# A change to a kernel

A Trainium2 kernel in raw Bass. Each change is traced through the code before it is run; then its result is given, and at the end why.

## The inputs

From the reference program:

~~~python
D_MODEL = 1024
BATCH = 1
SEQ = 512
DEPTH = 2
DEC_BATCH = 1
DEC_SEQ = 64
PAST_LEN = 512
CHUNK = 64
N_A_LAYERS = DEPTH // 2
N_B_LAYERS = DEPTH - N_A_LAYERS
M_HEADS = 8
M_DV = D_MODEL // M_HEADS
M_DK = M_DV // 2
M_IN = 2 * M_HEADS * M_DK + 2 * D_MODEL + 2 * M_HEADS
A_HEADS = 8
A_DH = D_MODEL // (2 * A_HEADS)
N_BUCKETS = 32
MAX_DISTANCE = 128
Q_BLOCK = 128
D_FF = -(-8 * D_MODEL // (3 * 256)) * 256
EPS = 1e-6
NEG_BIG = -1e30
kernel_name = 'yoco_mlstm_diffattn_stream_step'
_drawn_inputs = setup_inputs
def setup_inputs(seed: int = 0) -> dict:
    key = jax.random.key(seed)
    ks = jax.random.split(key, 40)
    def nrm(k, shape, scale):
        return jax.random.normal(k, shape, jnp.float32) * scale
    def gain(k, shape):
        return 1.0 + nrm(k, shape, 0.02)
    fan = D_MODEL ** -0.5
    b_in = nrm(ks[12], (N_A_LAYERS, M_HEADS), 0.1)
    b_f = jnp.linspace(3.0, 6.0, M_HEADS, dtype=jnp.float32)[None, :] + nrm(ks[13], (N_A_LAYERS, M_HEADS), 0.1)
    return {
        'x_prompt': nrm(ks[0], (BATCH, SEQ, D_MODEL), 1.0),
        'x_sample': nrm(ks[1], (DEC_BATCH, DEC_SEQ, D_MODEL), 1.0),
        'c_prompt': nrm(ks[2], (BATCH, D_MODEL), 1.0),
        'c_sample': nrm(ks[3], (DEC_BATCH, D_MODEL), 1.0),
        'state_mlstm_C': nrm(ks[4], (N_A_LAYERS, DEC_BATCH, M_HEADS, M_DK, M_DV), 0.1),
        'state_mlstm_n': nrm(ks[5], (N_A_LAYERS, DEC_BATCH, M_HEADS, M_DK), 0.1),
        'state_mlstm_m': jax.random.uniform(ks[6], (N_A_LAYERS, DEC_BATCH, M_HEADS), jnp.float32, 0.0, 2.0),
        'cache_k': nrm(ks[7], (DEC_BATCH, PAST_LEN, A_HEADS, 2, A_DH), 1.0),
        'cache_v': nrm(ks[8], (DEC_BATCH, PAST_LEN, A_HEADS, 2 * A_DH), 1.0),
        'ada_w': nrm(ks[9], (DEPTH, D_MODEL, 6 * D_MODEL), 0.5 * fan),
        'ada_b': nrm(ks[10], (DEPTH, 6 * D_MODEL), 0.02),
        'norm_g': gain(ks[11], (DEPTH, 2, D_MODEL)),
        'mlstm_w_in': nrm(ks[14], (N_A_LAYERS, D_MODEL, M_IN), fan),
        'mlstm_b_gates': jnp.concatenate([b_in, b_f], axis=-1),
        'mlstm_head_g': gain(ks[15], (N_A_LAYERS, M_HEADS, M_DV)),
        'mlstm_w_out': nrm(ks[16], (N_A_LAYERS, D_MODEL, D_MODEL), fan),
        'kv_norm_g': gain(ks[17], (D_MODEL,)),
        'w_k': nrm(ks[18], (D_MODEL, D_MODEL), fan),
        'w_v': nrm(ks[19], (D_MODEL, D_MODEL), fan),
        'k_norm_g': gain(ks[20], (A_DH,)),
        'attn_w_q': nrm(ks[21], (N_B_LAYERS, D_MODEL, D_MODEL), fan),
        'q_norm_g': gain(ks[22], (N_B_LAYERS, A_DH)),
        'attn_lambda': nrm(ks[23], (N_B_LAYERS, 4, A_DH), 0.1),
        'attn_head_g': gain(ks[24], (N_B_LAYERS, 2 * A_DH)),
        'attn_w_o': nrm(ks[25], (N_B_LAYERS, D_MODEL, D_MODEL), fan),
        'rel_bias': nrm(ks[26], (N_BUCKETS, A_HEADS), 0.5),
        'ffn_w_gate': nrm(ks[27], (DEPTH, D_MODEL, D_FF), fan),
        'ffn_w_up': nrm(ks[28], (DEPTH, D_MODEL, D_FF), fan),
        'ffn_w_down': nrm(ks[29], (DEPTH, D_FF, D_MODEL), D_FF ** -0.5),
    }
def setup_inputs(seed=0):
    import zlib
    import numpy as np
    out = dict(_drawn_inputs(seed))
    spreads = {}
    factors = {'mlstm_head_g': 8.0,
     'kv_norm_g': 2.85,
     'k_norm_g': 2.943,
     'q_norm_g': 8.0,
     'attn_head_g': 99.202,
     'cache_v': 35.438}
    for name, (base, spread) in spreads.items():
        noise = np.random.default_rng([zlib.crc32(name.encode()), seed]).standard_normal(out[name].shape)
        drawn = base * np.exp(spread * noise) if base else spread * noise
        out[name] = __import__('jax').numpy.asarray(drawn.astype(out[name].dtype))
    for name, factor in factors.items():
        out[name] = (out[name] * factor).astype(out[name].dtype)
    return out
~~~

## The kernel

This version passes the check below. Parts that the changes do not touch are left out, as marked.

~~~python
import math
from contextlib import ExitStack
import numpy as np
import concourse.bass as bass
from concourse import mybir
F32 = mybir.dt.float32
F32R = mybir.dt.float32r
ALU = mybir.AluOpType
ACT = mybir.ActivationFunctionType
AX = mybir.AxisListType
P = 128
D = 1024
KT = D // P
TP, TS = 512, 64
T = TP + TS
HT = T // 2
PH = TP - HT
TW = T + 2
TT = 5
H = 8
DK = 64
F = 2816
FT = F // P
FH = FT // 2
PAST = 512
EPS = 1e-6
NEG = -1e30
LINE = 704
# ... lines 29 to 31 left out
FFN_HALF = 2 * FH + KT
U_AK = U_FFN0 + 2 * FFN_HALF
U_AV, U_AQ, U_AO = U_AK + 8, U_AK + 16, U_AK + 24
# ... lines 35 to 43 left out
ADA_QUADS = 48
C_ID, C_MEAN, C_BLK, C_HEAD, C_OHC, C_CAUSAL, C_SEL2, C_ONE = 0, 128, 256, 384, 512, 576, 704, 768
NCONST = 776
# ... lines 47 to 53 stand in the diff
SPLIT3 = ((0, 0), (0, 1), (1, 0))
class Steps:
    def __init__(self, eng, sem):
        self.eng, self.sem, self.n, self.turns = eng, sem, 0, 0
# ... lines 58 to 60 left out
    def wait(self, but=0):
        self.eng.wait_ge(self.sem, self.turns + (self.n - but))
def loop(eng, count, body, steps=None, per_turn=0):
    if count == 1:
        body(0)
        return
    start = steps.n if steps else 0
    with eng.Fori(0, count) as i:
        if steps:
            steps.turns = i * per_turn
        body(i)
    if steps:
        assert steps.n - start == per_turn, (steps.n - start, per_turn)
        steps.n, steps.turns = start + per_turn * count, 0
def build(nc, x_in, cond, consts, small, oh_line, table, w_stream, w_down, ada_w, c0n_in, kcache, vcache,
          line_dram, y_out, cp_out, cs_out, m_out, k_out, vp_out, vs_out):
    with ExitStack() as ctx:
        sem = lambda name: ctx.enter_context(nc.semaphore(name))
        psum = ctx.enter_context(nc.psum_tensor("psum", [P, 8, 512], F32))
        base = -(-nc.sbuf_base // 32) * 32
        top = [base]
        def at(name, shape, offset, dt=F32):
            return nc.alloc_sbuf_tensor_at(name, shape, dt, offset=offset)
        def new(name, shape, dt=F32):
            off = top[0]
            top[0] += -(-int(np.prod(shape[1:])) * 4 // 32) * 32
            return at(name, shape, off, dt)
        half_act = KT * TW * 4
        arena = top[0]
        top[0] += 2 * FH * T * 4
        buf_at = [top[0], top[0] + 2 * half_act]
# ... lines 92 to 94 left out
        w_parts = [[new(f"w_{part}{s}", [P, FH, P], F32R) for part in ("hi", "lo")] for s in range(2)]
        raw_at = arena + 2 * FH * T * 4 + 4 * half_act + KT * T * 4
        tail_at = [raw_at + (n * FH + KT) * P * 4 for n in range(6)]
        ring_at = top[0]
        ada_ring = new("ada_ring", [P, 2, KT, P])
        cst = new("cst", [P, NCONST])
        sml = new("sml", [P, NSMALL])
        mod = new("mod", [P, 12 * KT, 2])
        gain = new("gain", [P, 4, KT, 2])
        rstd = new("rstd", [P, T])
        tmp = new("tmp", [P, 6, T])
# ... lines 106 to 118 left out
        off = buf_at[1] + half_act + LINE * 4 + 32
# ... lines 120 to 123 left out
        off = arena
# ... lines 125 to 131 left out
        c_sb = [at(f"c_sb{n}", [P, 2, 129], tail_at[n]) for n in range(3)]
        cs_sb = [at(f"cs_sb{n}", [P, 2, 129], tail_at[4 + n]) for n in range(2)]
        hid = [at(f"hid_{part}", [P, FH, T], arena + i * FH * T * 4, F32R) for i, part in enumerate(("hi", "lo"))]
        kt_sb = at("kt_sb", [P, H, T], arena)
        v_sb = at("v_sb", [P, TT, D], arena + H * T * 4)
# ... lines 137 to 152 stand in the diff
        cs_tiles = [cst[:, C_HEAD:C_HEAD + P].rearrange("p (k c) -> p k c", c=32),
                    cst[:, C_MEAN + 32:C_MEAN + P].rearrange("p (k c) -> p k c", c=32),
                    cs_last[:, :].unsqueeze(1)]
        cs_col = lambda k: cs_tiles[0][:, k, :] if k < 4 else cs_tiles[1][:, k - 4, :] if k < 7 else cs_last[:, :]
        mean_sq = cst[:, C_MEAN:C_MEAN + 1].broadcast_to([P, P])
# ... lines 158 to 171 left out
        hi_split, lo_split = sem("hi_split"), sem("lo_split")
        unit_done = sem("unit_done")
        evac = [sem(f"evac{s}") for s in range(2)]
        v_tail = sem("v_tail")
        sq_ready, acc_done, ms_ready, ms_read, y0_ready, rstd_ready = (
            sem(n) for n in ("sq_ready", "acc_done", "ms_ready", "ms_read", "y0_ready", "rstd_ready"))
        hi_ready = [sem(f"hi_ready{a}") for a in range(7)]
        lo_ready = [sem(f"lo_ready{a}") for a in range(7)]
# ... lines 180 to 193 left out
        den_read, ssq_ready, z_ready, fy_ready, f_ready, hn_act, hn_dve, turned, vn_ready = (
            sem(n) for n in ("den_read", "ssq_ready", "z_ready", "fy_ready", "f_ready", "hn_act", "hn_dve", "turned", "vn_ready"))
        ksq_ready, kms_ready, ky_ready, kz_ready, k_ready = (
# ... lines 197 to 202 stand in the diff
            sem(n) for n in ("sc_mm", "scored", "exped", "weighted", "at_mm", "at_ready", "av_done"))
        o_out, osq_ready, oms_ready, oz_ready, oy_ready, ov_ready = (
            sem(n) for n in ("o_out", "osq_ready", "oms_ready", "oz_ready", "oy_ready", "ov_ready"))
# ... lines 206 to 225 left out
        EPSC = tiny[:, 170:171]
        qgs, ahg = tiny[:, 168:169], tiny[:, 169:170]
        shift_sb = tiny[:, 172:176].rearrange("p (s g) -> p s g", g=2)
# ... lines 229 to 235 left out
        def wait_evac(eng, u0, i=0):
            if u0 // 2 > 0:
                eng.wait_ge(evac[u0 % 2], i + u0 // 2)
# ... lines 239 to 241 left out
        def _(sp):
            def load_unit(u0, i=0):
                src, blocks = (w_down, FH) if is_down(u0) else (w_stream, KT)
                if u0 >= 2:
                    sp.wait_ge(lo_split, i * 2 + (u0 - 1))
                sp.dma_start(raw[:, u0 % 2, 0:blocks * P], src[i * 2 + stream_index(u0)]).then_inc(raw_in[u0 % 2], 16)
# ... lines 248 to 294 left out
            def load_rows(h):
                if h == 0:
                    sp.wait_ge(rows_stored, 32)
                    sp.wait_ge(line_stored, 16)
                    sp.dma_start(m_out, row(R_MU, TP - 1)).then_inc(m_stored, 16)
                a, p = h % 2, h // 2
                sp.dma_start(dec[:, h, 0:T], line_dram[h, 1:2, 0:T].broadcast_to([P, T])).then_inc(rows_in[h // 4], 16)
                sp.dma_start(qw[a * DK:(a + 1) * DK, p, P:T], line_dram[h, 2:3, P:T].broadcast_to([DK, T - P])).then_inc(rows_in[h // 4], 16)
# ... lines 303 to 335 left out
            for u in range(85, 93):
                load_unit(u)
                spread_line(8 + u - 85)
            def load_head(h):
# ... lines 340 to 348 stand in the diff
                for c in range(2):
                    sp.dma_start(bias_s[c * TS:(c + 1) * TS, s],
# ... lines 351 to 362 stand in the diff
                load_pairs(U_FFN1 + hf * FFN_HALF + 2 * FH, KT // 2)
        @block.gpsimd
        def _(pool):
            steps = Steps(pool, pool_step)
            def split_unit(u0, i=0, parts=None):
                s, n = u0 % 2, (FH if is_down(u0) else KT)
                src = raw[:, s, 0:n * P]
                hi, lo = ((parts or w_parts[s])[part][:, 0:n].rearrange("p k c -> p (k c)") for part in range(2))
                pool.wait_ge(raw_in[s], i * 16 + 16 * (u0 // 2 + 1))
                if u0 >= 2 and parts is None:
                    pool.wait_ge(unit_done, i * 2 + (u0 - 1))
                separate(pool)
                pool.tensor_scalar(hi, src, 1.0, 0.0, ALU.mult, ALU.add).then_inc(hi_split, 1)
                pool.wait_ge(hi_split, i * 2 + (u0 + 1))
                pool.tensor_tensor(lo, src, hi.bitcast(F32), ALU.subtract).then_inc(lo_split, 1)
# ... lines 378 to 387 left out
            pool.memset(c0n[:, :, :, :], 0.0).then_inc(c_zero, 1)
            split_unit(0)
            split_unit(1)
# ... lines 391 to 408 stand in the diff
                    steps.wait()
                    steps(pool.tensor_scalar(t, t, -0.5, 1.5, ALU.mult, ALU.add))
# ... lines 411 to 417 stand in the diff
                split_pairs(U_FFN1 + hf * FFN_HALF, FH)
                split_pairs(U_FFN1 + hf * FFN_HALF + 2 * FH, KT // 2)
        @block.tensor
        def _(pe):
            mm = pe.matmul
            def project(u0, i, parts, nk=KT, shift=0, ready=None, bank=None, k0=0, k1=None, weights=None):
                s = u0 % 2
                weights = weights or w_parts[s]
                b = 2 * s if bank is None else bank
                if k0 == 0:
                    pe.wait_ge(lo_split, i * 2 + (u0 + 1))
                    wait_evac(pe, u0, i)
                for k in range(k0, nk if k1 is None else k1):
                    if ready:
                        pe.wait_ge(ready[0], ready[1] + k)
                    for n, (wp, ap) in enumerate(SPLIT3):
                        for half in range(2):
                            n_cols = HT + 2 * (half and shift)
                            last = mm(psum[:, b + half, 0:n_cols], weights[wp][:, k, :],
                                      parts[ap][:, k, half * HT:half * HT + n_cols],
                                      start=(k == 0 and n == 0), stop=(k == nk - 1 and n == 2))
                if k1 is None:
                    last.then_inc(unit_done, 1)
# ... lines 441 to 446 left out
            def modulate(p):
                for half in range(2):
                    pe.wait_ge(ada_in[half], 16 * (p + 1))
# ... lines 450 to 454 left out
            def project_values(u0, a, tails, ada0=None, between=None):
                parts = act[BUF[a]]
                for nh in range(2):
                    for kp in range(4):
                        u = u0 + 4 * nh + kp
                        s = u % 2
                        pe.wait_ge(lo_split, u + 1)
# ... lines 462 to 619 left out
            def ffn(u0, a, norm, hid0, quads=False):
                for hf in range(2):
                    f = u0 + hf * FFN_HALF
                    project(f, 0, act[BUF[a]], shift=1, ready=(lo_ready[a], 2) if hf == 0 else None)
                    if hf == 0:
                        if norm == N_FFN0:
                            pe.wait_ge(vn_ready, H)
                        else:
                            pe.wait_ge(oz_ready, H)
                            pe.wait_ge(oy_ready, H)
# ... lines 630 to 654 left out
            def head_sums(c0, i=0):
                pe.wait_ge(ksq_ready, i * 2 + (c0 + 1))
                if c0 > 0:
                    pe.wait_ge(ky_ready, i * 2 + c0)
                    pe.wait_ge(kz_ready, i * 2 + c0)
                else:
                    pe.wait_ge(rstd_ready, 3)
                for half in range(2):
                    last = mm(psum[:, 6 + half, 0:HT], cst[:, C_BLK:C_BLK + P], ksq[:, half * HT:(half + 1) * HT],
                              start=True, stop=True)
                last.then_inc(kms_ready, 1)
            def att_scores(g):
                h, qt = divmod(g, 5)
                if qt == 0:
                    pe.wait_ge(stream_in[h % 2], 80 * (h // 2 + 1))
# ... lines 670 to 688 stand in the diff
                last.then_inc(sc_mm, 1)
            project(U_AK, 0, act[1], ready=(lo_ready[A_KV], 1))
            pe.wait_ge(ms_read, 2)
# ... lines 692 to 700 left out
            def key_pair(i):
                project(U_AK + 2, i, act[1])
                head_sums(1, i)
                project(U_AK + 3, i, act[1])
                head_sums(2, i)
            loop(pe, 3, key_pair)
            pe.wait_ge(rcol_ready, 1)
# ... lines 708 to 729 stand in the diff
                        last = pe.transpose(psum[:, 4, kt * P:(kt + 1) * P], p[:, kt * P:(kt + 1) * P], ident)
                else:
                    for kt in range(5):
                        n = P if kt < 4 else TS
                        last = mm(psum[0:n, 4, kt * DK:(kt + 1) * DK], p[:, kt * P:kt * P + n], selr[:, h % 2, :],
                                  start=True, stop=True)
                last.then_inc(at_mm, 1)
            def att_values(g):
                h, qt = divmod(g, 5)
# ... lines 739 to 746 stand in the diff
                                  atr[:, g % 2, kt * P:(kt + 1) * P], start=(kt == 0), stop=(kt == qt))
                else:
# ... lines 749 to 794 stand in the diff
        def _(sa):
            steps = Steps(sa, act_step)
            af = sa.activation
            grp = ((0, 0, TP), (1, TP, T))
# ... lines 799 to 806 left out
            def norm_guess(n):
                sa.wait_ge(ms_read, n + 1 + (n > N_KV))
                af(rstd[:, :], tmp[:, 2, :], ACT.Abs_reciprocal_sqrt).then_inc(y0_ready, 1)
            def shift_hi(a, c):
                af(act[BUF[a]][0][:, :, T:TW], mod[:, c * KT:(c + 1) * KT, :], ACT.Copy).then_inc(hi_ready[a], 1)
            def scaled_hi(a, scale, m0, i=0):
# ... lines 813 to 815 left out
                last.then_inc(hi_ready[a], 1)
# ... lines 817 to 821 left out
            for tile, k0, k1 in ((cs_tiles[0], 0, 4), (cs_tiles[1], 4, 7), (cs_tiles[2], 7, 8)):
                af(tile[:, :, 0:2], cs_in[:, k0:k1, :], ACT.Silu).then_inc(silu_ready, 1)
# ... lines 824 to 829 left out
            for m in range(KT):
# ... lines 831 to 836 left out
                af(act[0][0][:, m, 0:T], xr[:, m, :], ACT.Copy).then_inc(hi_ready[A_IN], 1)
            sa.wait_ge(unit_done, 1)
            af(as2(row(R_IG)), psum[0:H, 0:2, 0:HT], ACT.Identity, bias=sml[0:H, S_BG:S_BG + 1])
            af(as2(row(R_F)), psum[32:32 + H, 0:2, 0:HT], ACT.Identity,
               bias=sml[32:32 + H, S_BG:S_BG + 1]).then_inc(evac[0], 1)
# ... lines 842 to 939 left out
            def hidden(c0, u0):
                def tile(i, first=False):
# ... lines 942 to 949 left out
                    af(hid[0][:, i, :], tmp[:, 5, :], ACT.Copy).then_inc(hhi_ready, 1)
# ... lines 951 to 957 left out
            sa.wait_ge(unit_done, U_FFN0 + FFN_HALF)
# ... lines 959 to 962 left out
            def kq_square(c, u):
                s = u % 2
                kq = kf[:, c % 2, :]
                sa.wait_ge(evac[s], u // 2 + 1)
                if c >= H:
                    for g, c0, c1 in grp:
                        steps(af(kq[:, c0:c1], kq[:, c0:c1], ACT.Identity, bias=shift_sb[:, c % 2, g:g + 1]))
                    steps.wait()
                if c >= 1:
                    sa.wait_ge(kms_ready, c)
                af(ksq[:, :], kq, ACT.Square).then_inc(ksq_ready, 1)
            def kq_guess(c):
                sa.wait_ge(kz_ready, c + 1)
                af(tmp[:, 3, :], tmp[:, 2, :], ACT.Abs_reciprocal_sqrt).then_inc(ky_ready, 1)
# ... lines 977 to 983 left out
            def att_values_out(nh):
                sa.wait_ge(unit_done, U_AV + 4 * nh + 4)
                for tt in (0, 1, 4):
                    r = slice(0, P) if tt < 4 else slice(TS, P)
                    n = P if tt < 4 else TS
                    last = af(v_sb[0:n, tt, 512 * nh:512 * nh + 512], psum[r, tt, :], ACT.Copy, scale=rcol[r, tt:tt + 1])
                    if tt == 1:
                        last.then_inc(evac[0], 2)
                last.then_inc(v_tail, 1)
            sa.wait_ge(rcol_ready, 1)
# ... lines 994 to 1012 stand in the diff
                sa.wait_ge(scored, g + 1)
                if qt < 4:
                    for c in range(2):
                        q = p[:, c * 512:c * 512 + (qt + 1) * P]
# ... lines 1017 to 1020 left out
            def att_by_key(g):
                qt = g % 5
                sa.wait_ge(at_mm, g + 1)
                if g >= 2:
                    sa.wait_ge(av_done, g - 1)
                n = (qt + 1) * P if qt < 4 else 4 * DK
                last = af(atr[:, g % 2, 0:n], psum[:, 4, 0:n], ACT.Copy)
# ... lines 1028 to 1071 stand in the diff
            feed(U_AO, N_FFN1, [(A_FFN1, gain_of(3))])
            norm_guess(N_FFN1)
            sa.wait_ge(kv_stored, 48)
            hidden(2 * FH, U_FFN1)
            sa.wait_ge(unit_done, U_FFN1 + FFN_HALF)
            hidden(3 * FH, U_FFN1 + FFN_HALF)
            d = U_FFN1 + FFN_HALF + 2 * FH
            for m in range(KT):
                sa.wait_ge(evac[(d + m) % 2], (d + m) // 2 + 1)
# ... lines 1081 to 1085 left out
        def _(ve):
# ... lines 1087 to 1089 left out
            tt_, ts_, stt = ve.tensor_tensor, ve.tensor_scalar, ve.scalar_tensor_tensor
# ... lines 1091 to 1094 left out
            def modulation(n0, n1, done, norm=None):
# ... lines 1096 to 1099 left out
                steps.wait()
                last = tt_(mod[:, n0:n1, :], by_unit(cols)[:, :, 0:2],
                           sml[:, S_ADAB + 2 * n0:S_ADAB + 2 * n1].rearrange("p (m g) -> p m g", g=2), ALU.add)
                if norm:
                    steps(last)
                    steps.wait()
# ... lines 1106 to 1108 left out
            def modulation_four(q, i=0):
# ... lines 1110 to 1113 left out
                tt_(mod[:, bass.ds(i * 4 + n0, 4), :], by_unit(quad_cols)[:, :, 0:2],
                    sml[:, bass.ds(i * 8 + (S_ADAB + 2 * n0), 8)].rearrange("p (m g) -> p m g", g=2), ALU.add).then_inc(quad_mod, 1)
# ... lines 1116 to 1347 left out
            def core_state(p):
                ve.wait_ge(state_mm, p + 1)
                halves2 = [(a, slice(a * DK, (a + 1) * DK)) for a in range(2)]
                add = lambda j: psum[:, 3, TS + 129 * j:TS + 129 * j + 129] if j < 3 else psum[:, 4, P:P + 129]
# ... lines 1352 to 1390 left out
            ve.wait_ge(lo_ready[A_HN], H)
# ... lines 1392 to 1410 left out
            def kq_raw(c, u):
                s = u % 2
                ve.wait_ge(unit_done, u + 1)
                if c >= 2:
                    ve.wait_ge(k_ready, c - 1)
                if c >= H:
                    ve.tensor_copy(shift_sb[:, c % 2, :], psum[:, 2 * s + 1, HT:HT + 2])
                tt_(as2(kf[:, c % 2, :]), halves(2 * s), as2(rstd[:, :]), ALU.mult).then_inc(evac[s], 1)
            def kq_mean(c):
                ve.wait_ge(kms_ready, c + 1)
                if c >= 1:
                    ve.wait_ge(k_ready, c)
                ts_(as2(tmp[:, 2, :]), halves(6), EPS, None, ALU.add).then_inc(kz_ready, 1)
            def kq_finish(c):
                ve.wait_ge(kz_ready, c + 1)
# ... lines 1426 to 1436 stand in the diff
                    ve.wait_ge(mask_ready, h + 1)
                if g >= 3:
                    ve.wait_ge(at_mm, g - 2)
                if qt < 4:
                    nk = (qt + 1) * P
                    for c in range(2):
                        steps(ve.tensor_tensor_reduce(p[:, c * 512:c * 512 + nk], psum[:, b + c, 0:nk],
                                                      bias_p[h % 2][:, 512 - nk:512], 1.0, -3e38, ALU.add, ALU.max,
                                                      mx[:, g % 3, c:c + 1]))
                    n = 2
                else:
                    steps(ve.tensor_tensor_reduce(as2(p[:, 0:T]), halves(b), as2(bias_s[:, h % 2, :]), 1.0, -3e38,
                                                  ALU.add, ALU.max, mx[:, g % 3, 0:1]))
                    n = 1
                steps.wait()
                ts_(nmx[:, g % 3, 0:n], mx[:, g % 3, 0:n], -1.0, None, ALU.mult).then_inc(scored, 1)
# ... lines 1453 to 1455 left out
            ts_(zcol, psum[:, 4, 0:TT], EPS, None, ALU.add).then_inc(ms_read, 1)
# ... lines 1457 to 1464 left out
            for nh in range(2):
                ve.wait_ge(unit_done, U_AV + 4 * nh + 4)
                for tt in (2, 3):
                    last = ts_(v_sb[:, tt, 512 * nh:512 * nh + 512], psum[:, tt, :], rcol[:, tt:tt + 1], None, ALU.mult)
# ... lines 1469 to 1484 stand in the diff
                ve.wait_ge(exped, g + 1)
                n = 2 if qt < 4 else 1
                steps(ve.reciprocal(r[:, 0:n], den[:, g % 3, 0:n]))
                steps.wait()
                if qt < 4:
                    nk = (qt + 1) * P
                    steps(ts_(p[:, 512:512 + nk], p[:, 512:512 + nk], r[:, 1:2], LAMC, ALU.mult, ALU.mult))
                    steps.wait()
                    stt(out=p[:, 0:nk], in0=p[:, 0:nk], scalar=r[:, 0:1], in1=p[:, 512:512 + nk],
                        op0=ALU.mult, op1=ALU.add).then_inc(weighted, 1)
                else:
# ... lines 1496 to 1519 stand in the diff
            acc_clear(4)
            residual(U_AO, LAYER + GATE_A, N_FFN1, [(A_FFN1, gain_of(3))])
            norm_rstd(N_FFN1)
# ... lines 1523 to 1552 left out
def _small(i):
# ... lines 1554 to 1557 left out
    s[:, S_KG] = np.tile(i["k_norm_g"], 2)
# ... lines 1559 to 1617 left out
~~~

## The check

Each version is built for the chip and then run in the instruction-level simulator with its race detector on. The run must end, and the outputs must be finite and agree with the reference within bounds. A version can fail by a data race, a semaphore race, a deadlock, NaN or inf, wrong values, a read of memory that it has not written, or a refusal by the build. The simulator fills memory that was never written with NaN and refuses most reads of bytes that still belong to an earlier tile. The race detector takes semaphore waits and drains, with what follows from them, as order. Queue order serves between TensorE's matmuls and transposes, except in the row-tile case below; on another engine it does not order a compute instruction's write after an earlier compute instruction's read, whatever the distance. It also counts as data races, when nothing orders them, two engines on one PSUM bank and 32-partition quadrant, reads included; two matmuls from different row tiles of one tiling mode into one bank and quadrant; and two Pool instructions in which different Q7 cores both read or both write the same 16 partitions, the cores being counted from each operand's start partition. A wait on an engine's compute instruction covers its earlier compute instructions. Most reads of SBUF or PSUM bytes last written under another tensor's name are refused, padding included.

## Change 1, to the kernel above

~~~diff
--- before.py
+++ after.py
@@ -47,7 +47,7 @@
 S_NG, S_KVG, S_MHG, S_KG, S_QG, S_AHG, S_BG, S_M0, S_LAM, S_ADAB = 0, 64, 80, 88, 89, 90, 91, 92, 93, 349
 NSMALL = S_ADAB + 192
 A_IN, A_HN, A_FFN0, A_KV, A_Q, A_O, A_FFN1 = range(7)
-BUF = [0, 1, 0, 1, 0, 1, 0]
+BUF = [0, 1, 0, 1, 0, 0, 1]
 SHIFT = [0, 0, 1, 0, 1, 0, 1]
 N_IN, N_FFN0, N_KV, N_FFN1 = range(4)
 GATE_A, SH_B, GATE_B, LAYER = 2, 3, 5, 6
@@ -137,16 +137,18 @@
         qn_off = arena + (H * T + TT * D) * 4
         kf = at("kf", [P, 2, T], qn_off)
         ksq = at("ksq", [P, T], qn_off + 8 * T)
-        q_sb = at("q_sb", [P, H, TW], buf_at[1])
-        o0 = buf_at[0]
+        o1 = buf_at[1]
         assert qn_off - arena + 12 * T + 8 * T <= 2 * FH * T * 4
         bias_s = at("bias_s", [P, 2, T], qn_off + 12 * T)
-        bias_p = [at(f"bias_p{s}", [P, 512], off) for s, off in enumerate((ring_at, o0))]
-        kc_sb = [at(f"kc_sb{s}", [P, PAST], off + 2048) for s, off in enumerate((ring_at, o0))]
-        vc_sb = [at(f"vc_sb{s}", [P, 4, P], off + 4096) for s, off in enumerate((ring_at, o0))]
-        sc = at("sc", [P, 3, 1024], o0 + 16896)
-        atr = at("atr", [P, 2, 512], o0 + 29184)
-        selr = at("selr", [P, 2, DK], o0 + 33280)
+        bias_p = [at(f"bias_p{s}", [P, 512], off) for s, off in enumerate((ring_at, o1))]
+        kc_sb = [at(f"kc_sb{s}", [P, PAST], off + 2048) for s, off in enumerate((ring_at, o1))]
+        vc_sb = [at(f"vc_sb{s}", [P, 4, P], off + 4096) for s, off in enumerate((ring_at, o1))]
+        sc = at("sc", [P, 3, 1024], o1 + 6144)
+        atr = at("atr", [P, 2, 512], o1 + 18432)
+        selr = at("selr", [P, 2, DK], o1 + 22528)
+        q_sb = at("q_sb", [P, 2, T], o1 + 23040)
+        zq, yq, tq = (at(f"q_norm{n}", [P, T], o1 + 23040 + (8 + 4 * n) * T) for n in range(3))
+        assert 23040 + 20 * T <= 2 * half_act
         ident = cst[:, C_ID:C_ID + P]
         one_col = cst[:, C_ONE:C_ONE + 1]
         cs_in = tmp[:, 5, 0:2 * KT].rearrange("p (k g) -> p k g", g=2)
@@ -197,6 +199,7 @@
             sem(n) for n in ("ksq_ready", "kms_ready", "ky_ready", "kz_ready", "k_ready"))
         rcol_ready, kv_stored, mask_ready = sem("rcol_ready"), sem("kv_stored"), sem("mask_ready")
         lam_dot, lam_exp, xr_ready = sem("lam_dot"), sem("lam_exp"), sem("xr_ready")
+        q_half_mm, q_half_read = sem("q_half_mm"), sem("q_half_read")
         diag_ready, wexp_ready, pv_done = sem("diag_ready"), sem("wexp_ready"), sem("pv_done")
         stream_in = [sem(f"stream_in{s}") for s in range(2)]
         sc_mm, scored, exped, weighted, at_mm, at_ready, av_done = (
@@ -340,9 +343,10 @@
                 s = h % 2
                 if h == 0:
                     sp.wait_ge(ada_mv, 16)
+                    sp.wait_ge(unit_done, U_AK)
                     sp.wait_ge(line_spread, 16 * H)
                 elif h == 1:
-                    sp.wait_ge(unit_done, U_AO)
+                    sp.wait_ge(unit_done, U_AQ)
                 else:
                     sp.wait_ge(av_done, 5 * (h - 1))
                 sp.dma_start(bias_p[s][:, :], bass.AP(line_dram.tensor, h * P * LINE + 191, [[LINE - 1, P], [1, 512]])).then_inc(stream_in[s], 16)
@@ -351,12 +355,15 @@
                                  bass.AP(line_dram.tensor, h * P * LINE + 63, [[LINE - 1, TS], [1, T]])).then_inc(stream_in[s], 16)
                 sp.dma_start(kc_sb[s][:, :], kcache[h]).then_inc(stream_in[s], 16)
                 sp.dma_start(vc_sb[s][:, :, :].rearrange("p k e -> p (k e)"), vcache[h]).then_inc(stream_in[s], 16)
-            for u in range(U_AK, U_AO + 4):
+            for u in range(U_AK, U_AQ + 3):
                 load_unit(u)
-                if u == U_AO:
+                if u == U_AK + 2:
                     load_head(0)
             for h in range(1, H):
+                load_unit(U_AQ + 2 + h)
                 load_head(h)
+            load_unit(U_AO + 2)
+            load_unit(U_AO + 3)
             load_pairs(U_AO + 4, 2)
             for hf in range(2):
                 load_pairs(U_FFN1 + hf * FFN_HALF, FH)
@@ -391,18 +398,19 @@
             split_unit(2, parts=w_q1)
             split_pairs(3, 26)
             pool.wait_ge(state_stored, 128)
-            for u0, pairs in ((55, 4), (63, 11), (85, 4), (93, 13)):
+            for u0, pairs in ((55, 4), (63, 11), (85, 4), (93, 9)):
                 split_pairs(u0, pairs)
             for h in range(-1, H):
                 if h + 1 < H:
+                    split_unit(U_AQ + 3 + h)
                     pool.wait_ge(stream_in[(h + 1) % 2], 80 * ((h + 1) // 2 + 1))
                     pool.memset(bias_p[(h + 1) % 2][0:64, 448:512], NEG).then_inc(mask_ready, 1)
                 if h >= 1:
-                    z, y, t, v, o = (tmp[:, n, :] for n in (1, 2, 3, 4, 5))
+                    z, y, t, o = (tmp[:, n, :] for n in (1, 2, 3, 5))
                     pool.wait_ge(oy_ready, h)
                     pool.wait_ge(oz_ready, h)
-                    if h >= 2:
-                        pool.wait_ge(lo_ready[A_O], h - 1)
+                    if h == 1:
+                        pool.wait_ge(kv_stored, 48)
                     steps(pool.tensor_tensor(t, y, y, ALU.mult))
                     steps.wait()
                     steps(pool.tensor_tensor(t, t, z, ALU.mult))
@@ -411,7 +419,7 @@
                     steps.wait()
                     steps(pool.tensor_tensor(t, t, y, ALU.mult))
                     steps.wait()
-                    pool.tensor_tensor(v, t, o, ALU.mult).then_inc(ov_ready, 1)
+                    pool.tensor_tensor(kt_sb[:, h - 1, :], t, o, ALU.mult).then_inc(ov_ready, 1)
                     pool.wait_ge(ov_ready, h)
             split_pairs(119, 3)
             for hf in range(2):
@@ -670,19 +678,18 @@
                     pe.wait_ge(k_ready, H + h + 1)
                 if g >= 2:
                     pe.wait_ge(scored, g - 1)
-                elif g == 0:
-                    wait_evac(pe, U_AO)
-                    wait_evac(pe, U_AO + 1)
-                b = 2 * (g % 2)
+                else:
+                    wait_evac(pe, U_AQ + 2 + g)
+                b = 2 * ((g + 1) % 2)
                 if qt < 4:
                     nk = (qt + 1) * P
                     for c in range(2):
                         r = slice(DK * c, DK * c + DK)
-                        last = mm(psum[:, b + c, 0:nk], q_sb[r, h, qt * P:(qt + 1) * P], kt_sb[r, h, 0:nk], start=True, stop=True)
+                        last = mm(psum[:, b + c, 0:nk], q_sb[r, h % 2, qt * P:(qt + 1) * P], kt_sb[r, h, 0:nk], start=True, stop=True)
                 else:
                     for c in range(2):
                         r = slice(DK * c, DK * c + DK)
-                        q = q_sb[r, h, TP:T]
+                        q = q_sb[r, h % 2, TP:T]
                         mm(psum[r, b, 0:HT], q, kc_sb[h % 2][r, 0:HT], start=True, stop=True)
                         mm(psum[r, b + 1, 0:PAST - HT], q, kc_sb[h % 2][r, HT:PAST], start=True, stop=True)
                         last = mm(psum[r, b + 1, PAST - HT:HT], q, kt_sb[r, h, TP:T], start=True, stop=True)
@@ -708,22 +715,50 @@
             project_values(U_AV, A_KV, 2)
             head_sums(7)
             project(U_AQ, 0, act[0], shift=1, ready=(lo_ready[A_Q], 2))
-            project(U_AQ + 1, 0, act[0], shift=1)
+            project(U_AQ + 1, 0, act[0], shift=1, k1=4)
             head_sums(8)
-            def query_pair(i):
-                project(U_AQ + 2, i, act[0], shift=1)
-                head_sums(9, i)
-                project(U_AQ + 3, i, act[0], shift=1)
-                head_sums(10, i)
-            loop(pe, 3, query_pair)
-            att_scores(0)
-            att_scores(1)
-            head_sums(15)
+            project(U_AQ + 1, 0, act[0], shift=1, k0=4)
+            def query_part(n, i0, i1):
+                u = U_AQ + n
+                if i0 == 0:
+                    pe.wait_ge(lo_split, u + 1)
+                    if n == 2:
+                        pe.wait_ge(kz_ready, H + 1)
+                    else:
+                        wait_evac(pe, u + 1)
+                elif i0 == 24:
+                    pe.wait_ge(q_half_read, n - 1)
+                for i in range(i0, i1):
+                    half, j = divmod(i, 3 * KT)
+                    wp, ap = SPLIT3[j % 3]
+                    n_cols = HT + 2 * half
+                    last = mm(psum[:, 7, 0:n_cols], w_parts[u % 2][wp][:, j // 3, :],
+                              act[0][ap][:, j // 3, half * HT:half * HT + n_cols], start=(j == 0), stop=(j == 3 * KT - 1))
+                if i1 == 24:
+                    last.then_inc(q_half_mm, 1)
+                elif i1 == 48:
+                    last.then_inc(unit_done, 1)
+            def query_sums(n):
+                pe.wait_ge(ksq_ready, H + n + 1)
+                pe.wait_ge(kz_ready, H + n)
+                if n >= 3:
+                    pe.wait_ge(oz_ready, n - 2)
+                mm(psum[:, 6, :], cst[:, C_BLK:C_BLK + P], ksq[:, 0:TP], start=True, stop=True)
+            def query_sums_sample(n):
+                if n >= 2:
+                    pe.wait_ge(at_ready, 5 * n - 7)
+                mm(psum[:, 4, 384:448], cst[:, C_BLK:C_BLK + P], ksq[:, TP:T], start=True, stop=True).then_inc(kms_ready, 1)
             def att_turn(g):
                 h, qt = divmod(g, 5)
                 pe.wait_ge(weighted, g + 1)
                 if g >= 1:
                     pe.wait_ge(at_ready, g)
+                if qt == 0 and h + 1 < H:
+                    pe.wait_ge(kz_ready, H + h + 2)
+                elif qt == 1 and h >= 1:
+                    pe.wait_ge(o_out, h)
+                elif qt == 2 and h >= 1:
+                    pe.wait_ge(oz_ready, h)
                 p = sc[:, g % 3]
                 if qt < 4:
                     for kt in range(qt + 1):
@@ -739,8 +774,8 @@
                 pe.wait_ge(at_ready, g + 1)
                 if h >= 1:
                     pe.wait_ge(o_out, h)
-                    if qt == 4:
-                        pe.wait_ge(oz_ready, h)
+                if qt == 4 and h + 2 < H:
+                    pe.wait_ge(kz_ready, H + h + 3)
                 if qt < 4:
                     for kt in range(qt + 1):
                         last = mm(psum[:, 5, qt * P:(qt + 1) * P], v_sb[:, kt, h * P:(h + 1) * P],
@@ -749,46 +784,67 @@
                     for kt in range(5):
                         n = P if kt < 4 else TS
                         w = vc_sb[h % 2][:, kt, :] if kt < 4 else v_sb[0:TS, 4, h * P:(h + 1) * P]
-                        last = mm(psum[:, 7, 0:TS], w, atr[0:n, g % 2, kt * DK:(kt + 1) * DK], start=(kt == 0), stop=(kt == 4))
+                        last = mm(psum[:, 4, 448:512], w, atr[0:n, g % 2, kt * DK:(kt + 1) * DK], start=(kt == 0), stop=(kt == 4))
                 last.then_inc(av_done, 1)
             def att_sums(h):
                 pe.wait_ge(osq_ready, h + 1)
+                pe.wait_ge(kz_ready, min(2 * H, H + h + 3))
                 if h >= 1:
                     pe.wait_ge(oz_ready, h)
-                    pe.wait_ge(oy_ready, h)
                 mm(psum[:, 6, :], mean_sq, tmp[:, 0, 0:TP], start=True, stop=True)
-                mm(psum[:, 7, 64:128], mean_sq, tmp[:, 0, TP:T], start=True, stop=True).then_inc(oms_ready, 1)
+            def att_sums_sample(h):
+                pe.wait_ge(o_out, h + 1)
+                pe.wait_ge(at_ready, min(5 * H, 5 * h + 6))
+                mm(psum[:, 4, 448:512], mean_sq, tmp[:, 0, TP:T], start=True, stop=True).then_inc(oms_ready, 1)
+            def out_step(k):
+                pe.wait_ge(lo_ready[A_O], k + 1)
+                for j in range(2):
+                    s = (U_AO + j) % 2
+                    for n, (wp, ap) in enumerate(SPLIT3):
+                        for half in range(2):
+                            last = mm(psum[:, 2 * s + half, 0:HT], w_parts[s][wp][:, k, :],
+                                      act[BUF[A_O]][ap][:, k, half * HT:(half + 1) * HT],
+                                      start=(k == 0 and n == 0), stop=(k == KT - 1 and n == 2))
+                    if k == KT - 1:
+                        last.then_inc(unit_done, 1)
             pe.wait_ge(v_tail, 4)
             for g in range(5 * H + 3):
-                if 2 <= g < 5 * H:
+                p, s = divmod(g, 5)
+                if g == 0:
+                    query_part(2, 0, 8)
+                if g < 5 * H:
                     att_scores(g)
+                if p + 2 < H and g > 0:
+                    query_part(p + 2, *((0, 8), (8, 16), (16, 24), (24, 36), (36, 48))[s])
+                if s == 1 and p + 1 < H:
+                    query_sums(p + 1)
+                elif s == 2 and p >= 1:
+                    att_values(g - 3)
+                elif s == 3 and p >= 1:
+                    att_sums(p - 1)
                 if 0 <= g - 2 < 5 * H:
                     att_turn(g - 2)
-                if g >= 3:
+                if s == 1 and p + 1 < H:
+                    query_sums_sample(p + 1)
+                elif s == 3 and p >= 1:
+                    att_sums_sample(p - 1)
+                if g >= 3 and (s != 2 or p == 0):
                     att_values(g - 3)
-                if g >= 8 and (g - 8) % 5 == 0 and g < 5 * H + 3:
-                    att_sums((g - 8) // 5)
-            pe.wait_ge(scored, 5 * H)
-            for j in range(2):
-                pe.wait_ge(lo_split, U_AO + j + 1)
-                wait_evac(pe, U_AO + j)
-            for k0, k1 in ((0, KT - 1), (KT - 1, KT)):
-                for j in range(2):
-                    s = (U_AO + j) % 2
-                    for k in range(k0, k1):
-                        pe.wait_ge(lo_ready[A_O], k + 1)
-                        if j == 0 and k == 2:
-                            att_sums(H - 1)
-                        for n, (wp, ap) in enumerate(SPLIT3):
-                            for half in range(2):
-                                last = mm(psum[:, 2 * s + half, 0:HT], w_parts[s][wp][:, k, :],
-                                          act[1][ap][:, k, half * HT:(half + 1) * HT],
-                                          start=(k == 0 and n == 0), stop=(k == KT - 1 and n == 2))
-                    if k1 == KT:
-                        last.then_inc(unit_done, 1)
+                if g >= 5 * H:
+                    if s == 0:
+                        pe.wait_ge(scored, 5 * H)
+                        for j in range(2):
+                            pe.wait_ge(lo_split, U_AO + j + 1)
+                            wait_evac(pe, U_AO + j)
+                    out_step(s)
+            for k in range(3, KT):
+                if k == 5:
+                    att_sums(H - 1)
+                    att_sums_sample(H - 1)
+                out_step(k)
             def o_pair(i):
-                project(U_AO + 2, i, act[1])
-                project(U_AO + 3, i, act[1])
+                project(U_AO + 2, i, act[BUF[A_O]])
+                project(U_AO + 3, i, act[BUF[A_O]])
             loop(pe, 3, o_pair)
             ffn(U_FFN1, A_FFN1, N_FFN1, 2 * FH)
         @block.scalar
@@ -994,19 +1050,25 @@
             att_values_out(0)
             att_values_out(1)
             kq_guess(H - 1)
-            for c in range(H, 2 * H):
-                if c > H:
-                    kq_guess(c - 1)
-                kq_square(c, U_AQ + c - H)
-                if c == H + 1:
-                    sa.wait_ge(k_ready, H)
-                    sa.wait_ge(evac[1], U_AQ // 2)
-                    sa.wait_ge(v_tail, 4)
-                    sa.dma_start(k_out, kt_sb[:, :, :]).then_inc(kv_stored, 16)
-                    sa.wait_ge(evac[0], U_AQ // 2 + 1)
-                    sa.dma_start(vp_out, v_sb[:, 0:4, :]).then_inc(kv_stored, 16)
-                    sa.dma_start(vs_out, v_sb[0:TS, 4, :]).then_inc(kv_stored, 16)
-            kq_guess(2 * H - 1)
+            kq_square(H, U_AQ)
+            sa.wait_ge(k_ready, H)
+            sa.wait_ge(evac[1], U_AQ // 2)
+            sa.wait_ge(v_tail, 4)
+            sa.dma_start(k_out, kt_sb[:, :, :]).then_inc(kv_stored, 16)
+            sa.wait_ge(evac[0], U_AQ // 2 + 1)
+            sa.dma_start(vp_out, v_sb[:, 0:4, :]).then_inc(kv_stored, 16)
+            sa.dma_start(vs_out, v_sb[0:TS, 4, :]).then_inc(kv_stored, 16)
+            kq_guess(H)
+            def query_z(n):
+                sa.wait_ge(kms_ready, H + n + 1)
+                sa.wait_ge(k_ready, H + n)
+                af(zq[:, TP:T], psum[:, 4, 384:448], ACT.Identity, bias=EPSC)
+                af(zq[:, 0:TP], psum[:, 6, :], ACT.Identity, bias=EPSC).then_inc(kz_ready, 1)
+            def query_guess(n):
+                sa.wait_ge(kz_ready, H + n + 1)
+                steps(af(yq[:, :], zq[:, :], ACT.Ln))
+                steps.wait()
+                af(yq[:, :], yq[:, :], ACT.Exp, scale=-0.5).then_inc(ky_ready, 1)
             def att_exp(g):
                 h, qt = divmod(g, 5)
                 p = sc[:, g % 3]
@@ -1028,44 +1090,68 @@
                 if qt == 4:
                     last = af(atr[0:TS, g % 2, n:n + DK], psum[0:TS, 4, n:n + DK], ACT.Copy)
                 last.then_inc(at_ready, 1)
-            def head_out(h):
+            def out_sample(h):
                 sa.wait_ge(av_done, 5 * h + 5)
                 if h >= 1:
                     sa.wait_ge(ov_ready, h)
-                af(tmp[:, 5, 0:TP], psum[:, 5, :], ACT.Copy)
-                af(tmp[:, 5, TP:T], psum[:, 7, 0:TS], ACT.Copy).then_inc(o_out, 1)
+                af(tmp[:, 5, TP:T], psum[:, 4, 448:512], ACT.Copy)
+            def out_prompt(h):
+                af(tmp[:, 5, 0:TP], psum[:, 5, :], ACT.Copy).then_inc(o_out, 1)
                 sa.wait_ge(o_out, h + 1)
                 if h >= 1:
                     sa.wait_ge(oms_ready, h)
                 af(tmp[:, 0, :], tmp[:, 5, :], ACT.Square).then_inc(osq_ready, 1)
-            def head_guess(h):
+            def z_sample(h):
                 sa.wait_ge(oms_ready, h + 1)
                 if h >= 1:
                     sa.wait_ge(ov_ready, h)
-                af(tmp[:, 1, 0:TP], psum[:, 6, :], ACT.Identity, bias=EPSC, scale=D / P)
-                af(tmp[:, 1, TP:T], psum[:, 7, 64:128], ACT.Identity, bias=EPSC, scale=D / P).then_inc(oz_ready, 1)
+                af(tmp[:, 1, TP:T], psum[:, 4, 448:512], ACT.Identity, bias=EPSC, scale=D / P)
+            def z_prompt(h):
+                af(tmp[:, 1, 0:TP], psum[:, 6, :], ACT.Identity, bias=EPSC, scale=D / P).then_inc(oz_ready, 1)
+            def head_guess(h):
                 sa.wait_ge(oz_ready, h + 1)
                 steps(af(tmp[:, 2, :], tmp[:, 1, :], ACT.Ln))
                 steps.wait()
                 af(tmp[:, 2, :], tmp[:, 2, :], ACT.Exp, scale=-0.5).then_inc(oy_ready, 1)
             def head_hi(h):
+                if h == 0:
+                    sa.wait_ge(unit_done, U_AO)
                 sa.wait_ge(ov_ready, h + 1)
-                af(act[1][0][:, h, 0:T], tmp[:, 4, :], ACT.Copy, scale=ahg).then_inc(hi_ready[A_O], 1)
+                af(act[BUF[A_O]][0][:, h, 0:T], kt_sb[:, h, :], ACT.Copy, scale=ahg).then_inc(hi_ready[A_O], 1)
             sa.preload_act_table_set("natural_log_exp_and_others")
             for g in range(5 * H):
+                p, s = divmod(g, 5)
+                queries, out = p + 1 < H, p >= 1
                 if g >= 2:
                     att_by_key(g - 2)
+                if s == 1 and queries:
+                    query_z(p + 1)
+                elif s == 2 and out:
+                    out_sample(p - 1)
+                elif s == 3 and out:
+                    z_sample(p - 1)
                 att_exp(g)
-                if g >= 7 and (g - 7) % 5 == 0:
-                    head_out((g - 7) // 5)
-                if g >= 9 and (g - 9) % 5 == 0:
-                    head_guess((g - 9) // 5)
-                if g >= 12 and (g - 12) % 5 == 0:
-                    head_hi((g - 12) // 5)
+                if s == 0 and queries:
+                    kq_square(H + p + 1, U_AQ + p + 1)
+                elif s == 1 and queries:
+                    query_guess(p + 1)
+                elif s == 2 and out:
+                    out_prompt(p - 1)
+                elif s == 3 and out:
+                    z_prompt(p - 1)
+                elif s == 4 and out:
+                    head_guess(p - 1)
+                if p == H - 2:
+                    head_hi(s)
+                elif p == H - 1 and s == 3:
+                    head_hi(5)
             att_by_key(5 * H - 2)
             att_by_key(5 * H - 1)
+            out_sample(H - 1)
+            out_prompt(H - 1)
             head_hi(H - 2)
-            head_out(H - 1)
+            z_sample(H - 1)
+            z_prompt(H - 1)
             head_guess(H - 1)
             head_hi(H - 1)
             shift_hi(A_FFN1, LAYER + SH_B)
@@ -1426,11 +1512,11 @@
                 ve.wait_ge(ky_ready, c + 1)
                 steps(newton(tmp[:, 3, :], tmp[:, 2, :], tmp[:, 4, :], tmp[:, 5, :]))
                 steps.wait()
-                dst, g = (kt_sb[:, c, :], sml[:, S_KG:S_KG + 1]) if c < H else (q_sb[:, c - H, 0:T], qgs)
+                dst, g = (kt_sb[:, c, :], sml[:, S_KG:S_KG + 1]) if c < H else (q_sb[:, (c - H) % 2, :], qgs)
                 stt(out=dst, in0=kf[:, c % 2, :], scalar=g, in1=tmp[:, 5, :], op0=ALU.mult, op1=ALU.mult).then_inc(k_ready, 1)
             def att_score(g):
                 h, qt = divmod(g, 5)
-                b, p = 2 * (g % 2), sc[:, g % 3]
+                b, p = 2 * ((g + 1) % 2), sc[:, g % 3]
                 ve.wait_ge(sc_mm, g + 1)
                 if qt == 0:
                     ve.wait_ge(stream_in[h % 2], 80 * (h // 2 + 1))
@@ -1469,16 +1555,30 @@
                 last.then_inc(evac[1], 2)
             kq_mean(H - 1)
             kq_finish(H - 1)
-            for c in range(H, 2 * H):
-                if c > H:
-                    kq_mean(c - 1)
-                kq_raw(c, U_AQ + c - H)
-                if c > H:
-                    kq_finish(c - 1)
-            att_score(0)
-            att_score(1)
-            kq_mean(2 * H - 1)
-            kq_finish(2 * H - 1)
+            kq_raw(H, U_AQ)
+            kq_mean(H)
+            kq_finish(H)
+            kq_raw(H + 1, U_AQ + 1)
+            def query_first(n):
+                ve.wait_ge(q_half_mm, n - 1)
+                tt_(kf[:, n % 2, 0:HT], psum[:, 7, 0:HT], rstd[:, 0:HT], ALU.mult).then_inc(q_half_read, 1)
+            def query_second(n):
+                u = U_AQ + n
+                ve.wait_ge(unit_done, u + 1)
+                ve.tensor_copy(shift_sb[:, n % 2, :], psum[:, 7, HT:HT + 2])
+                tt_(kf[:, n % 2, HT:T], psum[:, 7, 0:HT], rstd[:, HT:T], ALU.mult).then_inc(evac[u % 2], 1)
+            def query_newton(n):
+                ve.wait_ge(kz_ready, H + n + 1)
+                ve.wait_ge(ky_ready, H + n + 1)
+                steps(tt_(tq[:, :], yq[:, :], yq[:, :], ALU.mult))
+                steps.wait()
+                steps(stt(out=tq[:, :], in0=tq[:, :], scalar=-0.5, in1=zq[:, :], op0=ALU.mult, op1=ALU.mult))
+            def query_finish(n):
+                steps.wait()
+                steps(stt(out=yq[:, :], in0=tq[:, :], scalar=1.5, in1=yq[:, :], op0=ALU.add, op1=ALU.mult))
+                steps.wait()
+                stt(out=q_sb[:, n % 2, :], in0=kf[:, n % 2, :], scalar=qgs, in1=yq[:, :],
+                    op0=ALU.mult, op1=ALU.mult).then_inc(k_ready, 1)
             def att_weight(g):
                 h, qt = divmod(g, 5)
                 p, r = sc[:, g % 3], rec[:, g % 3]
@@ -1496,24 +1596,34 @@
                     ts_(selr[:, h % 2, :], cst[:, C_SEL2:C_SEL2 + DK], r[:, 0:1], VEC, ALU.mult, ALU.mult).then_inc(weighted, 1)
             def head_lo(h):
                 ve.wait_ge(hi_ready[A_O], h + 1)
-                stt(out=act[1][1][:, h, 0:T], in0=tmp[:, 4, :], scalar=ahg, in1=act[1][0][:, h, 0:T].bitcast(F32),
+                stt(out=act[BUF[A_O]][1][:, h, 0:T], in0=kt_sb[:, h, :], scalar=ahg, in1=act[BUF[A_O]][0][:, h, 0:T].bitcast(F32),
                     op0=ALU.mult, op1=ALU.subtract).then_inc(lo_ready[A_O], 1)
             for g in range(5 * H + 1):
-                if 2 <= g < 5 * H:
+                p, s = divmod(g, 5)
+                if g < 5 * H:
                     att_score(g)
                 if g >= 1:
                     att_weight(g - 1)
-                if 13 <= g < 5 * H and (g - 13) % 5 == 0:
-                    head_lo((g - 13) // 5)
+                if s == 2 and p + 2 < H:
+                    query_first(p + 2)
+                elif s == 4 and p + 2 < H:
+                    query_second(p + 2)
+                if s == 2 and p + 1 < H:
+                    query_newton(p + 1)
+                elif s == 3 and p + 1 < H:
+                    query_finish(p + 1)
+                if p == H - 2:
+                    head_lo(s)
+                elif p == H - 1 and s == 3:
+                    head_lo(5)
             head_lo(H - 2)
-            z, y, t, v, o = (tmp[:, n, :] for n in (1, 2, 3, 4, 5))
+            z, y, t, o = (tmp[:, n, :] for n in (1, 2, 3, 5))
             ve.wait_ge(oy_ready, H)
             ve.wait_ge(oz_ready, H)
             ve.wait_ge(ov_ready, H - 1)
-            ve.wait_ge(lo_ready[A_O], H - 1)
             steps(newton(y, z, t, t))
             steps.wait()
-            tt_(v, t, o, ALU.mult).then_inc(ov_ready, 1)
+            tt_(kt_sb[:, H - 1, :], t, o, ALU.mult).then_inc(ov_ready, 1)
             ve.wait_ge(ov_ready, H)
             head_lo(H - 1)
             shift_lo(A_FFN1, LAYER + SH_B)
~~~

### Trace

1. Hunks in order.
- `BUF`: A_O moves to buffer 0, A_FFN1 to buffer 1.
- Layout: `bias_p[1]`, `kc_sb[1]`, `vc_sb[1]`, `sc`, `atr`, `selr` move to `buf_at[1]`; `q_sb` gets two slots; `zq`, `yq`, `tq` are new.
- New semaphores `q_half_mm`, `q_half_read`.
- `load_head`: new `unit_done` thresholds; unit loads interleaved with head loads.
- Pool: one `split_unit` per head; the head output goes to `kt_sb[:, h - 1, :]`.
- `att_scores`: banks `2 * ((g + 1) % 2)`, new `wait_evac`.
- PE: `query_part` (bank 7), `query_sums` (bank 6), `query_sums_sample` (bank 4, 384:448), new waits in `att_turn`.
- `att_values` and `att_sums_sample`: bank 7 becomes bank 4, 448:512; `out_step`; new loop order.
- ACT: stores, `query_z`, `query_guess`, split output steps.
- DVE: `query_first`, `query_second`, `query_newton`, `query_finish`, `head_lo`.

2. Space in buffer 1. `half_act` = 8·578·4 = 18496, so the buffer holds 36992 bytes. Head streams take 0..6144, `sc` 6144..18432, `atr` ..22528, `selr` ..23040, `q_sb` (4608) ..27648, `zq`, `yq`, `tq` (2304 each) ..34560. No overlap, and the assert holds.

3. Reuse of buffer 1. `act[1]` feeds the key and value projections up to unit U_AQ−1. `load_head(1)` waits `unit_done, U_AQ`. `kq_finish(H)` follows `kq_raw(H)`, which waits `unit_done` U_AQ+1. `load_head(0)` writes `bias_s` over `hid` behind `sp.wait_ge(unit_done, U_AK)`. What `ada_mv` counts for the ring is in lines left out.

4. Unit counts. From `(93, 9)` and `split_pairs(119, 3)`: U_AK=93, U_AQ=109, U_AO=117. Pool splits 93..110, then 111 (h=−1) to 118 (h=6). SP loads up to 111, then 112..118, 119, 120. Does Pool block PE? Split 113 waits `unit_done` 112, given at g=4; PE needs it at g=10. Split 114 comes after `oy_ready` 1 (ACT, g=9) and is needed at g=15. Split 118 waits `unit_done` 117 (g=29) and is needed at g=40. No cycle appears on these trips.

5. Score banks. g=0: b=2, `wait_evac(pe, 111)` is `evac[1] >= 55`, raised by `kq_raw` of unit 109 (banks 2, 3). g=1: b=0, `evac[0] >= 56`, unit 110 (banks 0, 1). DVE `att_score` uses the same `b`.

6. Bank 7. n=2 waits `kz_ready` 9, which is `kq_mean(8)`, the reader of `halves(6)`. The second half waits `q_half_read` n−1, raised by `query_first(n)`. n=3 waits `wait_evac(pe, 113)`, `evac[1] >= 56`, from `query_second(2)`; n=7 waits `evac[1] >= 58`, unit 115. Each write has its wait.

7. Bank 6. `query_sums(n)` waits `kz_ready` H+n and, from n=3, `oz_ready` n−2 (`z_prompt`). For n=2 no `z_prompt` has yet run. `att_sums(0)` waits `kz_ready` 11, `query_z(2)`. Closed by those lines.

8. `kf`, `yq`, `q_sb`. `query_first(2)` overwrites `kf[:, 0]`, read by `kq_finish(8)`; PE waited `k_ready` 9 in `att_scores(0)` before raising `q_half_mm`, which orders it. `query_z(n)` waits `k_ready, H + n` before `zq` and then `yq` are rewritten. `query_finish(p+1)` comes after `sc_mm` 5p+4, which covers the previous readers of that `q_sb` slot. All three are written under their own names before being read.

9. Bank 4, first trips. g=1: `query_sums_sample(1)` follows `pe.wait_ge(v_tail, 4)`, and no `att_turn` has run. `att_turn(0)` waits `kz_ready` 10, covering both reads of `query_z(1)`. Trips g=2..5 pair `at_mm` and `at_ready` as before.

10. Bank 4 at g=6 (p=1, s=1). PE order: `att_scores(6)`, `query_part(3, 8, 16)`, `query_sums(2)`, `att_turn(4)`, `query_sums_sample(2)`, `att_values(3)`. `att_turn(4)` ends with `last.then_inc(at_mm, 1)`, value 5. ACT `att_by_key(4)` waits `at_mm` 5 and `av_done` 3, then reads `psum[:, 4, 0:256]` on all partitions and raises `at_ready` to 5. Is the write `mm(psum[:, 4, 384:448], ...)` ordered against that read?
- Write after read: it waits `at_ready, 5 * n - 7` = 3, already implied by the wait for 4 in `att_turn(4)`. The value that marks the read as done is 5. The `ksq_ready` 11 wait in `query_sums(2)` is an ACT instruction of trip 5, earlier than `att_by_key(4)`.
- Read after write: `at_mm` 5 belongs to a matmul issued before the write. `av_done` 3 is `att_values(2)`, issued at g=5. The wait for `kms_ready` 11 stands in `query_z(2)`, after `att_by_key(4)`.
Neither direction is ordered. The columns are disjoint, but the Trainium skill, "PSUM — Partial Sum Buffer", states that a different address in the same bank and quadrant still collides, and the check counts two engines on one bank and quadrant as a race. It recurs for n=3..7; at n=7 the wait is 28 against a needed 30.

11. Bank 4 at g=7. `att_values(4)` writes 448:512 behind `at_ready` 5 and `kz_ready` 11, before `att_turn(5)`. ACT runs `att_by_key(5)` (waits `at_mm` 6) and then `out_sample(0)`. `att_turn(6)` waits `o_out` 1, which covers `out_sample(0)`. With the extra write ahead of the turn, the `at_mm` wait covers it, so this trip is ordered.

12. Bank 4 at g=8. `att_turn(6)` raises `at_mm` to 7; `att_sums_sample(0)` follows and waits `o_out` 1 and `at_ready` 6. `att_by_key(6)` waits `at_mm` 7 and `av_done` 5 only, and its completion is `at_ready` 7. This is the same unordered pair as in step 10, two trips later. After the loop, `min(40, 41)` = 40 covers `att_by_key(39)`.

13. Head output in `kt_sb`. Pool waits `kv_stored, 48` at h=1, and `oy_ready` h follows from `av_done` 5h, after the scores of that head. The DVE write to `kt_sb[:, H - 1, :]` waits `ov_ready` 7, which carries the `kv_stored` wait. `head_hi(0)` waits `unit_done, U_AO` before overwriting `act[0]`. `lo_ready[A_O]` reaches 5 in p=6, 6 at g=38, then 7 and 8, matching `out_step` 0..7. New operands are ACT and DVE on PSUM with one PSUM input each, and Pool on SBUF only.

14. Ranking. No build refusal and no wait cycle was found ahead of g=6. The pair in step 10, a TensorE write to bank 4 against the ScalarE read in `att_by_key(4)`, lacks an ordering on every schedule and is met first; step 12 comes next. The run is expected to stop on a PSUM bank data race.

Verdict before the run: it fails with a data race (chance of passing: 4 in 100).

### Result

The version failed with a data race.

~~~text
PsumBankConflict: PSUM bank conflict (core 0): Activation READ(psum) and the earlier PE WRITE(psum) both use PSUM bank 4, partitions 0-31, and nothing orders them: the earlier instruction is PE instruction #6849 and engine Activation is only synchronized with PE instructions through #6848.
Prior Instruction I-6146 :  PE Matmult wait:S[at_ready]>=3 out=[dt.float32@psum_set+2432:[[4096, 128], [1, 64]]] in=[dt.float32@ksq_94_set+512:[[576, 128], [1, 64]], dt.float32@cst_56_set+256:[[776, 128], [1, 128]]] start_tensor_calc=True stop_tensor_calc=True tile_size=(128, 128) tile_position=(0, 0)  update:S[kms_ready]++1
Current Instruction I-9029 : ACT Activation wait:S[av_done]>=3 out=[dt.float32@atr_103_set:[[1024, 128], [1, 256]]] in=[dt.float32@psum_set+2048:[[4096, 128], [1, 256]], 0, 1, 0] func=ActivationFunctionType.Copy 
~~~

## Trying a fix

Step 10 found it: `query_sums_sample(2)` (I-6146, `at_ready>=3`) writes bank 4 while `att_by_key(4)` (I-9029, `av_done>=3`) may read. Step 12's `att_sums_sample` has the same slip. Each write needs the count of the preceding turn's read: `5 * n - 5` and `5 * h + 7`.

~~~diff
--- before.py
+++ after.py
@@ -747,5 +747,5 @@
             def query_sums_sample(n):
                 if n >= 2:
-                    pe.wait_ge(at_ready, 5 * n - 7)
+                    pe.wait_ge(at_ready, 5 * n - 5)
                 mm(psum[:, 4, 384:448], cst[:, C_BLK:C_BLK + P], ksq[:, TP:T], start=True, stop=True).then_inc(kms_ready, 1)
             def att_turn(g):
@@ -795,5 +795,5 @@
             def att_sums_sample(h):
                 pe.wait_ge(o_out, h + 1)
-                pe.wait_ge(at_ready, min(5 * H, 5 * h + 6))
+                pe.wait_ge(at_ready, min(5 * H, 5 * h + 7))
                 mm(psum[:, 4, 448:512], mean_sq, tmp[:, 0, TP:T], start=True, stop=True).then_inc(oms_ready, 1)
             def out_step(k):
~~~

At g=5n-4 the last turn is 5n-6, whose read raises `at_ready` to 5n-5; at g=5h+8 the counts are 5h+6 and 5h+7, capped at 40. ACT reaches each read before `query_z` or `z_sample`, so neither new wait closes a cycle. Later turns already wait for `kz_ready`, `o_out` and `oz_ready`. The remaining risk is a second fault hidden until now, in the ring reuse, the residual's buffer or other left-out lines; it seems moderate. Chance of passing: 80 in 100.

The patched version passed the check.

The run confirms both waits together; neither hunk was run alone, and the patched version was not run on a chip. The patch cures the fault: each sample-sum write now follows the read that it could meet. It gives up an overlap, since TensorE waits for ScalarE's copy of the turn just issued. Issuing the sums in the loop ahead of `att_turn(g - 2)`, the order that step 11 found safe for `att_values(4)`, is another place to mend: the `ksq_ready` and `o_out` waits already put them after ScalarE's copy of the turn before.

## Why change 1 failed

The rule that decides both pairs is the one step 10 cites from the Trainium skill, "PSUM — Partial Sum Buffer": two engines may not use one bank and quadrant unordered, even on disjoint columns. In the original kernel the attention sample sums used bank 7, and the attention loop paired bank 4 through `at_mm` and `at_ready`.

On a chip, an overlap in time raises `PSUM_COLLISION` and can give the reader wrong data, by that page (not run).

The trace in hindsight. Step 10 decided it. The pair in step 12 is not reported by the message; the patched version orders it with a wait of its own, so no run shows whether it would have been reported alone. That version keeps the layout, unit counts, issue order and the waits on banks 0 to 3, 6 and 7, so its simulator pass agrees with steps 2 to 8 and 13. Step 3 left `ada_mv` open on left-out lines; steps 5, 6 and 9 rested on `evac` and `v_tail` totals partly raised in left-out lines.

To carry over. When a change moves a small matmul output into spare columns of a PSUM bank and quadrant that another engine reads, check it against each such read. Either the write is issued no later than a matmul or drain whose increment the reader waits on, directly or through another engine, or it is ordered after that read, by its own wait or by an earlier one in its queue, unless something else that follows from waits and drains orders the two. Disjoint columns in one bank and quadrant do not keep the two apart.
